# A change to a kernel

A Trainium2 kernel in raw Bass. Each change is traced through the code before it is run; then its result is given, and at the end why.

## The inputs

From the reference program:

~~~python
D_MODEL = 1024
BATCH = 1
SEQ = 1024
DEPTH = 1
CHUNK = 64
POOL_WIDTH = 1024
POOL_WINDOWS = (2, 4, 8, 16)
POOL_GROUPS = len(POOL_WINDOWS)
POOL_GROUP_WIDTH = POOL_WIDTH // POOL_GROUPS
HGRN_WIDTH = 1024
HGRN_EXPAND = 128
HGRN_HEADS = HGRN_WIDTH // HGRN_EXPAND
HGRN_HEAD_V = HGRN_WIDTH // HGRN_HEADS
MIX_WIDTH = POOL_WIDTH + HGRN_WIDTH
IN_WIDTH = 2 * POOL_WIDTH + 4 * HGRN_WIDTH
EPS = 1e-6
MIX_WIDTH_2 = D_MODEL
HEAD_DIM = 64
ATTN_WIDTH = MIX_WIDTH_2 // 2
ATTN_HEADS = ATTN_WIDTH // HEAD_DIM
SGU_WIDTH = MIX_WIDTH_2 - ATTN_WIDTH
SGU_GROUP_DIM = 64
SGU_GROUPS = SGU_WIDTH // SGU_GROUP_DIM
SGU_CHUNK = 128
DILATED_PATTERNS = ((128, 1), (512, 4), (2048, 16))
BLOCK_Q = 128
ROPE_THETA = 500000.0
ROT_DIM = HEAD_DIM // 4
ROT_HALF = ROT_DIM // 2
D_FF = ((8 * D_MODEL // 3 + 255) // 256) * 256
IN_PROJ_WIDTH = 3 * ATTN_WIDTH + 2 * SGU_WIDTH
RMS_EPS = 1e-6
LN_EPS = 1e-5
_drawn_inputs = setup_inputs
def setup_inputs(seed=0):
    out = dict(first_inputs(seed))
    for name, value in second_inputs(seed + 1).items():
        if name != "x":
            out[name + "_2"] = value
    return out
def setup_inputs(seed=0):
    import zlib
    import numpy as np
    out = dict(_drawn_inputs(seed))
    spreads = {}
    factors = {'ada_b': 3.178,
     'pool_scale': 12.975,
     'hgrn_norm_w': 10.055,
     'sgu_ln_gain_2': 6.401,
     'sgu_ln_bias_2': 35.819}
    for name, (base, spread) in spreads.items():
        noise = np.random.default_rng([zlib.crc32(name.encode()), seed]).standard_normal(out[name].shape)
        drawn = base * np.exp(spread * noise) if base else spread * noise
        out[name] = __import__('jax').numpy.asarray(drawn.astype(out[name].dtype))
    for name, factor in factors.items():
        out[name] = (out[name] * factor).astype(out[name].dtype)
    return out
~~~

## The kernel

This version passes the check below. Parts that the changes do not touch are left out, as marked.

~~~python
import math
from contextlib import ExitStack
import numpy as np
import concourse.bass as bass
import concourse.mybir as mybir
F32 = mybir.dt.float32
F32R = mybir.dt.float32r
I32 = mybir.dt.int32
ACT = mybir.ActivationFunctionType
ALU = mybir.AluOpType
AX = mybir.AxisListType
P = 128
D = 1024
S = 1024
KT = D // P
NT = S // P
HALF = 512
PAGE = 1024
HEADS = 8
# ... lines 20 to 23 left out
GROUPS = 4
# ... lines 25 to 42 left out
VEC = [("ada_b", 24), ("norm_pre_w", 8), ("pool_scale", 8), ("hgrn_lower_bounds", 8),
       ("hgrn_norm_w", 1), ("pre_mix_norm_2", 8), ("attn_out_norm_2", 4), ("sgu_out_norm_2", 4),
       ("pre_ffn_norm_2", 8), ("sgu_b_spatial_2", 8)]
VROW, VROWS = {}, 0
for _name, _n in VEC:
    VROW[_name] = VROWS
    VROWS += _n
U_HGRN = 0
U_POOL = U_HGRN + 4 * HEADS
U_OUT = U_POOL + 4 * GROUPS
U_IN2 = U_OUT
U_OUT2 = U_IN2 + 20
U_DOWN = U_OUT2
RAW = 4
# ... lines 57 to 59 left out
OUT = {name: a + 1 for a, name in enumerate(("U2", "U3", "C22", "U4", "C21", "C11", "C12"))}
READ_BY = {"S2": "U2", "S1": "U4", "S3": "U3", "A22": "C21", "A12": "C11", "S4": "C12"}
W_SLOT = {"A11": 0, "S2": 1, "S1": 2, "A12": 3, "S3": 4, "A22": 5, "S4": 6}
X_OF = {"A11": "B11", "S2": "T2", "S1": "T1", "S3": "T3", "A22": "T4", "A12": "B21", "S4": "B22"}
BANK_OF = {name: b for b, name in enumerate(FIRST_PRODUCTS)}
# ... lines 65 to 68 left out
D_OP = {name: a for a, name in enumerate(DOWN)}
# ... lines 70 to 84 left out
O_TAIL = 2
O_BASE = 8
O_LANDED = {"B11": (0, 1), "T2": (0, 2), "T4": (0, 3), "T3": (2, 1), "T1": (2, 2), "B22": (4, 1), "B21": (6, 1)}
# ... lines 88 to 94 stand in the diff
O_S1, O_S2, O_S4 = 4, 12, 34
O_C = {"X": 0, "U2": 4, "U3": 8, "C22": 12, "U4": 16, "C21": 20, "C12": 24, "C11": 28}
O_BANKS = {2: None, 3: "U2", 4: "C22", 5: "C21", 6: "C12"}
# ... lines 98 to 102 left out
Q_POOL = {"T3": 0, "T2": QJ, "T1": 2 * QJ, "S3": 3 * QJ, "S1": 4 * QJ, "T4": 5 * QJ, "S4": 6 * QJ}
# ... lines 104 to 118 left out
C_U, C_G, C_Q, C_F, C_V, C_GH = 0, 8, 16, 24, 32, 40
IN2_BLOCKS = [0, 4, 1, 2, 3]
B_IQ, B_IK, B_IV, B_IU, B_IVS = [IN2_BLOCKS.index(_b) for _b in range(5)]
# ... lines 122 to 128 left out
X_BANKS = 7
KEEP_WARM = 44
ACC_OPS = KT + 1
CHUNK_BUFS = 4
# ... lines 133 to 138 left out
def program(nc, ap):
    ctx = ExitStack()
    with ctx:
        def sb(name, shape, dt=F32):
            return ctx.enter_context(nc.sbuf_tensor(name, shape, dt))
# ... lines 144 to 155 left out
        arena = sb("arena", [P, 27 * PAGE])
        arena_at = nc.sbuf_base - 27 * PAGE * 4
        ident = sb("ident", [P, P])
        ones = sb("ones", [P, P])
# ... lines 160 to 162 left out
        psum = ctx.enter_context(nc.psum_tensor("psum", [P, 8, HALF], F32))
# ... lines 164 to 169 left out
        def page(i, n=1):
            return arena[:, i * PAGE:(i + n) * PAGE]
        def tiles(i, n=NT):
            return page(i, n).rearrange("p (t c) -> p t c", c=PAGE)
# ... lines 174 to 179 left out
        silu_c = st[:, 0:8]
        c_col = silu_c
# ... lines 182 to 185 left out
        lb_tmp = st[:, 48:56]
        ss = st[:, 56:72]
# ... lines 188 to 199 left out
        X0 = 0
        ADA = 8
        ACC = 26
        GATE_W = 25
        VECS, SQUARES = 20, 21
# ... lines 205 to 217 left out
        chunk_w = lambda c: page(ADA + 2 * (c % CHUNK_BUFS), 2).rearrange("p (k c) -> p k c", c=2 * P)
# ... lines 219 to 222 left out
        first_raw_k = lambda s: (first_raw if s < 2 else w_raw)[:, s, :].rearrange("p (k c) -> p k c", c=P)
        gate_part = [page(GATE_W)[:, h * HALF:(h + 1) * HALF] for h in range(2)]
        acc_mm = psum[:, X_BANKS, P:P + 2 * KT]
# ... lines 226 to 311 left out
        raw_in = [sem(f"raw_in{i}") for i in range(RAW)]
        w_rounded, w_ready, w_used = sem("w_rounded"), sem("w_ready"), sem("w_used")
        c_in, const_in, vec_in, pos_in, row_in = sem("c_in"), sem("const_in"), sem("vec_in"), sem("pos_in"), sem("row_in")
        x_in = [sem(f"x_in{t}") for t in range(NT)]
        ada_in = [sem(f"ada_in{i}") for i in range(4)]
        gate_in, gate_acc = [sem(f"gate_in{h}") for h in range(2)], sem("gate_acc")
        ones_set, silu_done, ada_acc, mod_mm, mod_done = (sem("ones_set"), sem("silu_done"), sem("ada_acc"),
                                                          sem("mod_mm"), sem("mod_done"))
        lb_step = sem("lb_step")
        ss_done, ms_done, sqrt_done, rstd_done = sem("ss_done"), sem("ms_done"), sem("sqrt_done"), sem("rstd_done")
        xn_done, tr_full, hi_done, lo_done = sem("xn_done"), sem("tr_full"), sem("hi_done"), sem("lo_done")
# ... lines 323 to 343 left out
        mean_done, var_done, lnorm = sem("mean_done"), sem("var_done"), sem("lnorm")
# ... lines 345 to 359 left out
        b_in = [(s_, 64) for s_ in ada_in] + [(bias_in, 16), (freq_in, FREQ_BASE + 16)]
        b22_taken, t_sum, t_rounded = sem("b22_taken"), sem("t_sum"), sem("t_rounded")
        x_ready = {"T1": sem("t1_ready"), "T2": sem("t2_ready"), "T3": sem("t3_ready"), "T4": sem("t4_ready"),
# ... lines 363 to 365 left out
        tw_in, tw_done, tw_sent = spat_in, s0_done, freq_in
        ob_in = [(c_in, 16), (const_in, 32), (vec_in, 16 * len(VEC)), (gate_in[0], 16 * (KT + 1)), (rc_in, 16), (pw_in, 32), (pos_in, 16)]
        qb_in = {"B11": (c_in, 112), "B12": (const_in, 128), "B22": (rc_in, 48), "B21": (vec_in, 16 * len(VEC) + 64)}
# ... lines 369 to 376 left out
        def landed_b(name, j):
            q, turn = O_LANDED[name]
            s_, base = ob_in[q + (j // 4 if name != "B21" else 0)]
            return s_, base + (32 * turn if name != "B21" else 64)
# ... lines 381 to 383 left out
        w_in_fm, gate_fm, up_fm = fm(ap["w_in"]), fm(ap["w_gate_2"]), fm(ap["w_up_2"])
# ... lines 385 to 389 left out
        def _(sp):
            ada_v = ap["ada_w"][0].rearrange("(k p) n -> k p n", p=P)
            ada_c = ap["ada_w"][0].rearrange("(k p) (a f c) -> a f p k c", p=P, a=3, c=P)
            def load_chunk(c):
                for a in range(2):
                    sp.dma_start(chunk_w(c)[:, :, a * P:(a + 1) * P], ada_c[a][c]).then_inc(ada_in[c % 4], 16)
            def load_x0(t):
                sp.dma_start(tiles(X0)[:, t, :], ap["x"][0, t * P:(t + 1) * P, :]).then_inc(x_in[t], 16)
            def slot_fm(s):
                return w_raw[:, s, :].rearrange("p (k c) -> p k c", c=P)
            def slot_tm(s):
# ... lines 401 to 429 stand in the diff
                load(s, slot_fm(s), w_in_fm[1 + (C_F, C_GH)[s]])
            sp.dma_start(lvl_mask[:], ap["k_level_mask"]).then_inc(const_in, 16)
            sp.dma_start(pos.bitcast(I32), ap["positions_2"][0].rearrange("(t p) -> p t", p=P), allow_slow_non_contiguous=True).then_inc(pos_in, 16)
            def load_head(h, slots=range(4)):
                for s in slots:
                    sp.wait_ge(w_ready, 4 * h + s - 3)
                    load(s, slot_fm(s), w_in_fm[h + (C_F, C_GH, C_V, C_Q)[s]])
            def load_t(h):
                for name in T_NAMES:
                    b = T_OF[name]
                    sp.dma_start(t_page[name], out_w[int(b[1] == "1")][int(b[2] == "2")][:, bass.ds(2 * h, 2), :]).then_inc(tw_in, 16)
            def store_t(h):
                sp.wait_ge(tw_done, 4 * h + 4)
                for name in T_NAMES:
# ... lines 444 to 460 stand in the diff
                if m >= 2:
                    sp.wait_ge(gate_acc, m - 1)
# ... lines 463 to 469 left out
            for i, g in enumerate(G_ORDER):
                for s in range(4):
                    sp.wait_ge(w_ready, U_POOL + 4 * i + s - 3)
                    load(s, slot_fm(s), w_in_fm[2 * g + s // 2 + (C_U, C_G)[s % 2]])
                    if (i, s) == (2, 2):
                        sp.wait_ge(task_full, TASKS * (HEADS - 1) + TASK_O)
# ... lines 476 to 481 left out
            sp.wait_ge(w_used, U_OUT)
            for j in range(0, OJ, 2):
                load_out("B11", j)
            for name in ("T3", "B22"):
                for j in range(0, OJ, 2):
                    load_out(name, j)
            for j in range(0, OJ, 2):
                sp.wait_ge(ob_lo, O_BASE + j + 2)
                load_out("T2", j)
            for j in range(0, OJ, 2):
                sp.wait_ge(ob_lo, O_BASE + OJ + j + 2)
                load_out("T1", j)
# ... lines 494 to 496 left out
            for j in range(0, OJ, 2):
                sp.wait_ge(ob_lo, O_BASE + 2 * OJ + j + 2)
                load_out("T4", j)
            sp.wait_ge(o_ssum, O_BASE + O_POOL["S4"] + OJ)
            for t in T_ORDER:
                sp.dma_start(XO[:, t, :], ap["x"][0, t * P:(t + 1) * P, :]).then_inc(x_in[t], 16)
            sp.wait_ge(o_step, ON - 4)
            for b, blk in enumerate(IN2_BLOCKS):
                for s in range(4):
                    sp.wait_ge(w_ready, U_IN2 + 4 * b + s - 3)
                    load(s, slot_tm(s), w_in2_tm[blk][s])
            sp.wait_ge(w_ready, U_DOWN)
            sp.wait_ge(w_used, U_DOWN)
            for name in ("B12", "B22", "B11", "B21"):
                sp.dma_start(q_tile[name], out2_w[int(name[1] == "1")][int(name[2] == "2")]).then_inc(qb_in[name][0], 16)
            def load_x(t):
                sp.dma_start(XR[:, t, :], x_mid[0][t]).then_inc(x_in[t], 16)
            sp.wait_ge(spilled[0], 16 * NT)
            sp.wait_ge(tr_full, T_BASE[3] + 4)
# ... lines 516 to 590 left out
            for n in range(6, DN):
# ... lines 592 to 598 left out
                if n in (59, 70):
# ... lines 600 to 602 left out
                    for t in range(4):
                        sp.dma_start(x[:, t, :], x_mid[1][t0 + t]).then_inc(x_in[t0 + t], 16)
            for a, t in enumerate(range(NT)):
# ... lines 606 to 609 left out
        def _(pool):
            unit_scale = ones[:].rearrange("p (a n) -> p a n", a=1).to_broadcast([P, KT, P])
            def split(u, s, landed, after, by_act=0):
                c = s % 2
                raw = w_raw[:, s, :]
                pool.wait_ge(raw_in[s], landed)
                if after is not None:
                    pool.wait_ge(*after)
                pool.tensor_tensor(w_hi[:, c, :].rearrange("p (a n) -> p a n", n=P), raw.rearrange("p (a n) -> p a n", n=P),
                                   unit_scale, ALU.mult).then_inc(w_rounded, 1)
                pool.wait_ge(w_rounded, u + (2 * KT - 3 - by_act))
                pool.tensor_tensor(w_lo[:, c, :], raw, w_hi[:, c, :].bitcast(F32), ALU.subtract).then_inc(w_ready, 1)
            TT = pool.tensor_tensor
            for s in range(4):
                pool.wait_ge(raw_in[s], 16)
# ... lines 625 to 631 left out
                pool.wait_ge(w_rounded, 2 * k + 2)
                x = TT(first_lo[:, :, at], w_raw[:, 2:4, at], first_hi[:, :, at].bitcast(F32), ALU.subtract)
                x.then_inc(first_ready, 1) if k < KT - 1 else x.then_inc(w_ready, 2)
# ... lines 635 to 652 stand in the diff
                A11, A12, A21, A22 = [o_raw[x][j] for x in ("A11", "A12", "A21", "A22")]
                if name == "S3":
                    out, x, y, op = o_raw["S3"][j], A21, A11, ALU.subtract
# ... lines 656 to 667 left out
            pool.wait_ge(w_used, U_OUT)
            pool.wait_ge(o_done, HEADS)
# ... lines 670 to 691 left out
            for s in range(4):
                split(U_IN2 + 4 + s, s, 16 * (U_IN2 // 4) + 32, (w_used, U_IN2 + (1, 2, 5, 6)[s]), 4)
            with pool.Fori(U_IN2 // 4 + 2, U_DOWN // 4) as i:
                for s in range(4):
                    split(4 * i + s, s, 16 * i + 16, (w_used, 4 * i + s - 1), 4)
            def q_sum(name, j):
                A11, A12, A21, A22, S3 = [q_raw[x][:, j, :] for x in ("A11", "A12", "A21", "A22", "S3")]
                B11, B12, B22, B21, T2, T1 = [q_tile[x][:, j, :] for x in ("B11", "B12", "B22", "B21", "T2", "T1")]
                if name == "T3":
                    out, x, y, op = B12, B12, B22, ALU.subtract
                elif name == "T2":
                    pool.wait_ge(o_ssum, Q_POOL0 + Q_POOL["T3"] + j + 1)
                    out, x, y, op = T2, B11, B12, ALU.subtract
                elif name == "T1":
                    pool.wait_ge(o_ssum, Q_POOL0 + Q_POOL["T2"] + j + 1)
                    out, x, y, op = T1, B22, T2, ALU.subtract
# ... lines 708 to 714 left out
                elif name == "T4":
                    pool.wait_ge(ob_lo, Q_BLO + j + 1)
                    pool.wait_ge(o_ssum, Q_POOL0 + Q_POOL["T1"] + j + 1)
# ... lines 718 to 746 left out
            for s in range(2):
                pool.wait_ge(raw_in[s], 16 * (U_DOWN // 4 + 1))
            pool.wait_ge(tr_full, T_BASE[4])
# ... lines 750 to 761 left out
            for q, name in enumerate(FIRST_PRODUCTS):
                if q == 4:
                    pool.wait_ge(tr_full, T_BASE[4] + KT)
# ... lines 765 to 773 left out
            for k in range(4):
                pool.wait_ge(t_rounded, 12 + k + 1)
                TT(x_lo["T4"][:, k, :], r21[:, k, :], x_hi["T4"][:, k, :].bitcast(F32), ALU.subtract).then_inc(x_ready["T4"], 1)
# ... lines 777 to 790 left out
        def _(pe):
# ... lines 792 to 814 left out
            def transposes(n, src, order=range(KT), ready=None):
                ring = T_SLOTS[n]
                for a, k in enumerate(order):
# ... lines 818 to 824 left out
                    mm.then_inc(tr_full, 1)
# ... lines 826 to 828 left out
            def transpose_half(n, half, ks, src=None):
                for k in ks:
# ... lines 831 to 836 left out
                    mm.then_inc(tr_full, 1)
# ... lines 838 to 848 left out
            x0 = tiles(X0)
            def x_transposes(half):
                for k in range(KT):
# ... lines 852 to 854 left out
                    for a in range(4):
                        t = 4 * half + a
# ... lines 857 to 874 stand in the diff
            def first_k(u, half, k):
                wh, wl = [x[:, k * P:(k + 1) * P] for x in first_weights(u)]
# ... lines 877 to 881 left out
            pe.wait_ge(ones_set, 1)
            for _ in range(KEEP_WARM):
                pe.matmul(psum[:, X_BANKS, 0:P], ones[:], ones[:], start=True, stop=True)
            pe.wait_ge(const_in, 16)
            pe.wait_ge(xn_done, 4)
# ... lines 887 to 895 stand in the diff
                fm_unit(j % 2, out).then_inc(w_used, 1)
            def blocks128(x, i):
# ... lines 898 to 947 left out
            def task_ms(h):
                pe.wait_ge(sq_done, h + 1)
                for half in range(2):
                    mm = pe.matmul(psum[:, 4 + half, :], ones[:], page(B_SQ)[:, half * HALF:(half + 1) * HALF], start=True, stop=True)
# ... lines 952 to 977 left out
            for k in range(KT):
# ... lines 979 to 986 left out
                for u in range(3):
                    for half in range(2):
                        mm = first_k(u, half, k)
                    if k == KT - 1:
                        mm.then_inc(w_used, 1)
                first_k(3, 0, k)
            pe.wait_ge(mod_done, 2 * KT + 1)
            for k in range(KT):
                mm = first_k(3, 1, k)
            mm.then_inc(w_used, 1)
            def gate_rows():
# ... lines 998 to 1001 left out
                mm.then_inc(mod_mm, 1)
            def z_half(it, j, half):
# ... lines 1004 to 1009 left out
                if half:
                    mm.then_inc(w_used, 1)
# ... lines 1012 to 1014 left out
            def pool_slot(g, j):
                if j % 2 == 0:
                    pe.wait_ge(pu_done, 2 * g + j // 2) if g or j else pe.wait_ge(vt_done, HEADS)
                else:
                    pe.wait_ge(pg_done, 2 * g + j // 2) if g or j > 1 else pe.wait_ge(q_done, HEADS)
# ... lines 1020 to 1022 left out
            def pool_mix(g):
# ... lines 1024 to 1027 left out
                for dt in range(2):
                    if g:
                        pe.wait_ge(pmix_done, 2 * g + dt - 1)
                    else:
                        pe.wait_ge(o1_done if dt == 0 else ln_done, HEADS)
                    if g == GROUPS - 2 and dt == 1:
                        pe.wait_ge(mod_done, 2 * KT + 2)
# ... lines 1035 to 1040 left out
            def pool_half(j, half):
# ... lines 1042 to 1045 left out
                if half:
                    mm.then_inc(w_used, 1)
# ... lines 1048 to 1189 left out
            def q_transpose(k):
                for t in range(NT):
                    mm = pe.transpose(blocks128(two_banks(Q_SLOT[k]), t), (att_o, u_b)[k // 4][:, t, (k % 4) * P:(k % 4 + 1) * P], ident[:])
                mm.then_inc(tr_full, 1)
# ... lines 1194 to 1249 left out
            def b_transpose(k):
                if k >= 2:
                    pe.wait_ge(x_ready["B22"], k - 1)
                for e in range(2):
# ... lines 1254 to 1256 left out
                    mm.then_inc(tr_full, 1)
# ... lines 1258 to 1288 left out
            def gu_pair(i):
                for q, name in enumerate(PRODUCTS):
# ... lines 1291 to 1298 left out
            with pe.Fori(1, FT) as i:
# ... lines 1300 to 1331 left out
        def _(act):
            A = act.activation
            def copy(out, in_):
                return A(out, in_, ACT.Copy)
# ... lines 1336 to 1345 stand in the diff
            def take_hi(n, mul=None, order=range(KT)):
                for a, k in enumerate(order):
                    act.wait_ge(tr_full, T_BASE[n] + a + 1)
# ... lines 1349 to 1353 left out
            def take_hi_half(n, half, mul):
                for k in range(KT):
                    act.wait_ge(tr_full, T_BASE[n] + KT * (1 - half) + k + 1)
                    A(h_hi[:, k, half * HALF:(half + 1) * HALF], psum[:, half_bank(n, half) + k % 4, :], ACT.Identity,
                      scale=mul(k)).then_inc(hi_done, 1)
# ... lines 1359 to 1366 stand in the diff
                A(q, q, ACT.Sqrt).then_inc(sqrt_done, 1)
            def xt_copy(half, k):
                i = x_turn(half, k)
                act.wait_ge(tr_full, i + 1)
                copy(spare_lo[:, k, half * HALF:(half + 1) * HALF], psum[:, i % X_BANKS, :]).then_inc(xt_act, 1)
            def first_round(k):
# ... lines 1373 to 1383 stand in the diff
            act.wait_ge(rstd_done, 2)
            for t in (2, 3):
                A(tiles(X0)[:, t, :], tiles(X0)[:, t, :], ACT.Identity, scale=rstd[:, t:t + 1]).then_inc(xn_done, 1)
# ... lines 1387 to 1390 left out
            for s in range(4):
                act.wait_ge(raw_in[s], 16)
            first_round(0)
            first_round(1)
            for k in range(KT):
                act.wait_ge(mod_done, 2 * k + 3)
# ... lines 1397 to 1407 left out
            A(lb_tmp, lb_tmp, ACT.Exp).then_inc(silu_done, 1)
# ... lines 1409 to 1416 left out
            def front(it, z0):
                act.wait_ge(w_used, z0 + 1)
# ... lines 1419 to 1421 left out
            def gate_sig(it):
                act.wait_ge(w_used, 4 * it + 2)
# ... lines 1424 to 1432 left out
            def take_q(it, z0, slot=1):
                act.wait_ge(w_used, z0 + 4)
# ... lines 1435 to 1437 left out
            def take_v(it, z0, slot=0):
                act.wait_ge(w_used, z0 + 3)
# ... lines 1440 to 1453 left out
            def o_squares(h):
                act.wait_ge(task_full, TASKS * h + TASK_O)
                A(page(B_SQ), two_banks(3), ACT.Square).then_inc(sq_done, 1)
# ... lines 1457 to 1487 left out
            def pool_in(g, j):
                act.wait_ge(w_used, U_POOL + 4 * g + j + 1)
# ... lines 1490 to 1497 left out
            act.wait_ge(fc_done, HEADS)
# ... lines 1499 to 1524 left out
            def take_b11(mul, ks):
                for k in ks:
                    act.wait_ge(tr_full, T_BASE[4] + k + 1)
# ... lines 1528 to 1530 left out
            def take_b22(mul):
                take_p1(0, 0)
                act.wait_ge(spilled_a, 16 * 4)
                for k in range(4):
                    act.wait_ge(tr_full, T_BASE[4] + KT + 2 * k + 2)
# ... lines 1536 to 1542 left out
                for k in range(4):
                    act.wait_ge(t_sum, 4 * k + 4)
                    copy(x_hi["T4"][:, k, :], r21[:, k, :]).then_inc(t_rounded, 1)
# ... lines 1546 to 1556 left out
            def out_square(name, t, i, col_, e=0):
# ... lines 1558 to 1560 left out
                A((page(24)[:, 0:HALF], JUNK3)[e], o_c[name][:, t, :], ACT.Square, accum_out=ss[:, col_:col_ + 1]).then_inc(ysq_done, 1)
            def out_root(r, e=0):
                act.wait_ge(ms_done, M_RES[e] + r + 1)
                q = ms_pair[r % 2][:, (2 if r in (2, 5) else 0):(2 if r in (0, 3) else 4)]
                A(q, q, ACT.Sqrt).then_inc(sqrt_done, 1)
# ... lines 1566 to 1569 left out
            def out_x(pair, e=0):
                x = (XO, XR)[e]
                for a, t in enumerate(PAIRS[pair]):
                    act.wait_ge(res_done, NT * e + 2 * pair + a + 1)
                    act.wait_ge(ss_done, (NT, 32)[e] + 2 * pair + a)
                    A(page(25), x[:, t, :], ACT.Square, accum_out=ss[:, t:t + 1]).then_inc(ss_done, 1)
                    act.dma_start(x_mid[e][t], x[:, t, :]).then_inc(spilled_a if e and pair < 2 else spilled[e], 16)
            act.wait_ge(w_used, U_OUT)
            act.wait_ge(w_ready, U_OUT)
            act.wait_ge(o_done, HEADS)
# ... lines 1580 to 1604 left out
            def in2_round(s):
# ... lines 1606 to 1609 left out
                act.wait_ge(raw_in[s], 16 * (U_IN2 // 4) + 16)
# ... lines 1611 to 1628 left out
            act.wait_ge(tr_full, T_BASE[2])
            act.wait_ge(ss_done, 16)
# ... lines 1631 to 1641 left out
            def gelu(b, dst, kw):
                for a, t in enumerate(T_ORDER):
                    if a < NT - 1:
                        act.wait_ge(in2_full, 7 * b + a + 1)
                    else:
                        act.wait_ge(w_used, U_IN2 + 4 * b + 4)
                    A(dst[:, t, :], psum[:, t, :], ACT.Gelu, **kw(t)).then_inc(in2_free, 1)
            gelu(B_IVS, vs_b, lambda t: {"accum_out": sums[:, t:t + 1]})
# ... lines 1650 to 1656 stand in the diff
            act.wait_ge(spat_full, 1)
            copy(page(SPAT_T), two_banks(0)).then_inc(spat_tr, 1)
            take_hi(2)
# ... lines 1660 to 1666 left out
            def mix_square(x, i, t, col_):
                act.wait_ge(ss_done, 16 + i)
                A(JUNK3, x[:, t, :], ACT.Square, accum_out=ss[:, col_:col_ + 1]).then_inc(ss_done, 1)
            for n in range(N + 2):
                if n >= 2:
                    pt_copy(n - 2)
                if n < N:
                    w = (n // AH + 1) * P
                    act.wait_ge(s_moved, n + 1)
                    A(probs[n % 4][:, 0:w], probs[n % 4][:, 0:w], ACT.Exp, scale=-1.0, bias=neg_max[:, n % 8:n % 8 + 1],
                      accum_out=den_[:, n:n + 1]).then_inc(p_done, 1)
# ... lines 1678 to 1688 left out
            def q_raw_copy(k):
                act.wait_ge(tr_full, T_BASE[3] + Q_ORDER.index(k) + 1)
                A(spare[:, k, :], two_banks(Q_SLOT[k]), ACT.Identity, scale=cols[:, VROW["attn_out_norm_2"] + k:VROW["attn_out_norm_2"] + k + 1]).then_inc(hi_done, 2)
# ... lines 1692 to 1702 left out
            def q_hi_b(n, name, j):
                if n >= 4:
                    act.wait_ge(o_step, Q_STEP + n - 3)
                x = {"P7": "T3", "P6": "T2", "P5": "T1", "P4": "T4"}.get(name)
# ... lines 1707 to 1767 left out
            def round_next(i, par, name):
                if name == "A11":
                    for u in range(2):
                        act.wait_ge(raw_in[2 * (1 - par) + u], 8 * i + (16 * (U_DOWN // 4 + 1) + 8 * par))
# ... lines 1772 to 1778 left out
            def round_b(n):
# ... lines 1780 to 1782 left out
                elif name == "P1" and j < 8:
                    act.wait_ge(raw_in[j // 2], 16 * (U_DOWN // 4 + FT // 2 + 1))
# ... lines 1785 to 1817 left out
            def square(y, t, col_, ready, i):
                act.wait_ge(sums_out, OUT0 + ready)
                act.wait_ge(ysq_done, 32 + i)
                A(h_lo[:, 7, 0:HALF], y[:, t, :], ACT.Square, accum_out=ss[:, col_:col_ + 1]).then_inc(ysq_done, 1)
            def token_root(i, t):
                act.wait_ge(ms_done, M_RES[2] + i + 1)
                A(ms[:, t:t + 1], ms[:, t:t + 1], ACT.Sqrt).then_inc(sqrt_done, 1)
# ... lines 1825 to 1842 left out
        def _(dve):
# ... lines 1844 to 1853 left out
            def take_lo(n, mul=None, order=range(KT)):
                for a, k in enumerate(order):
# ... lines 1856 to 1868 left out
            dve.memset(ones[:], 1.0).then_inc(ones_set, 1)
            def small_vectors():
                dve.wait_ge(mod_mm, 1)
                dve.tensor_copy(cols[:], psum[:, X_BANKS, 0:VROWS]).then_inc(mod_done, 1)
                dve.wait_ge(mod_done, 1)
            def lower_bounds():
                TT(lb_tmp, col("hgrn_lower_bounds", 0, 8), col("hgrn_lower_bounds", 0, 8), ALU.subtract).then_inc(lb_step, 1)
                dve.wait_ge(silu_done, 2)
                dve.reciprocal(lb, lb_tmp).then_inc(lb_step, 1)
                dve.wait_ge(lb_step, 2)
                TT(lb_tmp, lb_tmp, lb, ALU.mult).then_inc(lb_step, 1)
                dve.wait_ge(lb_step, 3)
# ... lines 1881 to 1888 stand in the diff
                dve.reciprocal(rstd[:, 4 * half:4 * half + 4], ms[:, 4 * half:4 * half + 4]).then_inc(rstd_done, 1)
                dve.wait_ge(rstd_done, M_NORM[1 - half] + 1)
            def x_scale(t):
                TS(tiles(X0)[:, t, :], tiles(X0)[:, t, :], rstd[:, t:t + 1], None, ALU.mult).then_inc(xn_done, 1)
            def xt_copy(half, k):
                i = x_turn(half, k)
# ... lines 1895 to 1901 stand in the diff
                    acc = chunk_acc(c, k % 2)
                    if k < 2:
                        TS(acc, w[:, k, :], silu_c[:, k:k + 1], None, ALU.mult).then_inc(ada_acc, 1)
                    else:
                        dve.wait_ge(ada_acc, base + k - 1)
                        STT(acc, w[:, k, :], silu_c[:, k:k + 1], acc, ALU.mult, ALU.add).then_inc(ada_acc, 1)
                dve.wait_ge(ada_acc, base + KT)
                TT(chunk_acc(c, 0), chunk_acc(c, 0), chunk_acc(c, 1), ALU.add).then_inc(ada_acc, 1)
            def chunk_shift(c):
                dve.wait_ge(mod_mm, c + 2)
                by_chunk = lambda x: x.rearrange("p (a k) -> p k a", a=2)[:, c, :]
                TT(by_chunk(mod), acc_mm[:, 2 * c:2 * c + 2], by_chunk(col("ada_b", 0, 16)), ALU.add).then_inc(mod_done, 1)
                dve.wait_ge(mod_done, 2 * c + 2)
                STT(mul_a[:, c:c + 1], mod[:, 8 + c:9 + c], 1.0, col("norm_pre_w", c), ALU.add, ALU.mult).then_inc(mod_done, 1)
# ... lines 1916 to 1938 stand in the diff
                chunk_shift(k)
                if k + 1 < KT:
                    chunk_sum(k + 1)
# ... lines 1942 to 1945 left out
            def gate_g(it):
                dve.wait_ge(gsig_done, it + 1)
                m = arena[:, bass.ds((MIX + 8 + it) * PAGE, PAGE)]
# ... lines 1949 to 1957 left out
            def decay_sums(it):
                dve.wait_ge(lf_done, it + 1)
                for c in range(NT):
                    x = dve.tensor_tensor_scan(b_chunks[:, c, :], ones[:], b_chunks[:, c, :], 0.0, ALU.mult, ALU.add)
# ... lines 1962 to 2108 left out
            def gate_sum(m):
# ... lines 2110 to 2114 left out
                if k == 0:
                    TS(acc, gate_part[h], silu_c[:, 0:1], None, ALU.mult).then_inc(gate_acc, 1)
                elif k < KT:
                    STT(acc, gate_part[h], silu_c[:, k:k + 1], acc, ALU.mult, ALU.add).then_inc(gate_acc, 1)
                else:
                    TT(acc[0:1, :], acc[0:1, :], gate_part[h][0:1, :], ALU.add).then_inc(gate_acc, 1)
            def gate_rows():
                dve.wait_ge(mod_mm, KT + 2)
                dve.wait_ge(row_in, 32)
                TT(gate_row, two_banks(3), page(NPOST), ALU.mult).then_inc(mod_done, 1)
# ... lines 2125 to 2148 left out
            def take_b22(mul):
                for k in range(4):
                    b12, b22 = [psum[:, 4 + (2 * k + e) % 4, :] for e in range(2)]
                    dve.wait_ge(tr_full, T_BASE[4] + KT + 2 * k + 2)
# ... lines 2153 to 2193 left out
            def first_half(t0, n_sq, e=0):
                dve.wait_ge(ysq_done, 16 * e + n_sq)
                TS(ms_half0[:, t0:t0 + 4], ss[:, t0:t0 + 4], 1.0 / D, EPS, ALU.mult, ALU.add).then_inc(sum_done, 1)
            def out_ms(r, y, x, e=0):
# ... lines 2198 to 2203 left out
                if x is not None:
                    dve.wait_ge(ss_done, (NT, 32)[e] + 2 * x + 2)
# ... lines 2206 to 2208 left out
            def out_rstd(r, y, x, e=0):
# ... lines 2210 to 2217 left out
                if y is not None:
                    for a, t in enumerate(PAIRS[y]):
                        dve.wait_ge(x_in[t], 16 * (e + 2))
                        dve.wait_ge(ycp_done, 16 * e + 8 * (y // 2) + 4 + 2 * (y % 2) + a + 1)
                        STT(X[:, t, :], Y[:, t, :], rs[:, a:a + 1], X[:, t, :], ALU.mult, ALU.add).then_inc(res_done, 1)
            dve.wait_ge(o_done, HEADS)
# ... lines 2224 to 2284 left out
            dve.wait_ge(tr_full, T_BASE[2])
# ... lines 2286 to 2313 left out
            rstep(TS(ang2, ang, math.pi / 2, None, ALU.add))
            wrapped(ang2)
            assert steps_r[0] == ROPE_STEPS
# ... lines 2317 to 2323 stand in the diff
                    x = TS(vs_b[:, t, :], vs_b[:, t, :], mean[:, t:t + 1], rstd[:, t:t + 1], ALU.add, ALU.mult)
                x.then_inc(lnorm, 1)
                dve.wait_ge(lnorm, 1)
# ... lines 2327 to 2330 left out
            def in2_copy(b, dst, scale):
                if b == 0:
                    dve.wait_ge(spilled[0], 16 * NT)
                for a, t in enumerate(T_ORDER):
                    if a < NT - 1:
                        dve.wait_ge(in2_full, 7 * b + a + 1)
                    else:
                        dve.wait_ge(w_used, U_IN2 + 4 * b + 4)
# ... lines 2339 to 2362 left out
            def spatial(g):
                dve.wait_ge(sgu_full, g + 1)
                ug = u_b[:, :, g * DH:(g + 1) * DH]
                STT(ug, psum[:, 1 + 2 * (g % 2), :].rearrange("p (t c) -> p t c", c=DH), col("sgu_b_spatial_2", g), ug,
# ... lines 2367 to 2380 left out
            for n in range(AH * NT):
# ... lines 2382 to 2392 left out
                if n == N_SGU_NORM - 2:
                    dve.wait_ge(ss_done, 16 + NT)
# ... lines 2395 to 2401 left out
            def q_raw_copy(k):
                dve.wait_ge(tr_full, T_BASE[3] + Q_ORDER.index(k) + 1)
                TS(spare[:, k, :], two_banks(Q_SLOT[k]), cols[:, VROW["attn_out_norm_2"] + k:VROW["attn_out_norm_2"] + k + 1], None, ALU.mult).then_inc(lo_done, 2)
# ... lines 2405 to 2439 left out
            dve.wait_ge(ss_done, 16 + 2 * NT)
# ... lines 2441 to 2508 left out
            def sum_next(i, par, name):
                A11, A12, A21, A22 = [a_raw(x, 1 - par) for x in ("A11", "A12", "A21", "A22")]
                if name == "S1":
                    for u in range(2):
                        dve.wait_ge(raw_in[2 * (1 - par) + u], 8 * i + (16 * (U_DOWN // 4 + 1) + 8 * par))
# ... lines 2514 to 2518 left out
                dve.wait_ge(gw_ready, NPR * i + (order.index(name) + 1))
# ... lines 2520 to 2730 left out
~~~

## The check

Each version is built for the chip and then run in the instruction-level simulator with its race detector on. The run must end, and the outputs must be finite and agree with the reference within bounds. A version can fail by a data race, a semaphore race, a deadlock, NaN or inf, wrong values, a read of memory that it has not written, or a refusal by the build. The simulator fills memory that was never written with NaN and refuses most reads of bytes that still belong to an earlier tile. The race detector takes semaphore waits and drains, with what follows from them, as order. Queue order serves between TensorE's matmuls and transposes, except in the row-tile case below; on another engine it does not order a compute instruction's write after an earlier compute instruction's read, whatever the distance. It also counts as data races, when nothing orders them, two engines on one PSUM bank and 32-partition quadrant, reads included; two matmuls from different row tiles of one tiling mode into one bank and quadrant; and two Pool instructions in which different Q7 cores both read or both write the same 16 partitions, the cores being counted from each operand's start partition. A wait on an engine's compute instruction covers its earlier compute instructions. Most reads of SBUF or PSUM bytes last written under another tensor's name are refused, padding included.

## Change 1, to the kernel above

~~~diff
--- before.py
+++ after.py
@@ -88,7 +88,8 @@
 O_TILE = {"P1": "B11", "P7": "T3", "P6": "T2", "P5": "T1", "P4": "T4", "P3": "B22", "P2": "B21"}
 T_GROUPS = OJ // 2
 T_NAMES = ["T3", "T2", "T1", "T4"]
-T_PAGES = {"T3": 0, "T2": 13, "T1": 14, "T4": 15}
+T_PAGES = {"T3": 0, "T2": 26, "T1": 14, "T4": 15}
+T_HEAD = 2
 T_OF = {"T3": "B12", "T2": "B11", "T1": "B22", "T4": "B21"}
 S0_BASE, SPAT_BASE, FREQ_BASE = 4 * T_GROUPS, 64 * T_GROUPS, 64 * T_GROUPS
 O_POOL = {"S3": 0, "S1": OJ, "S2": 2 * OJ, "S4": 3 * OJ}
@@ -401,29 +402,20 @@
                 return w_raw[:, s, :].rearrange("p (k c) -> p k c", c=HALF)
             def load(s, dst, src):
                 sp.dma_start(dst, src).then_inc(raw_in[s], 16)
+            sp.dma_start(c_col, ap["c"].rearrange("a (k p) -> p (a k)", p=P), allow_slow_non_contiguous=True).then_inc(c_in, 16)
             for t in (4, 6, 0, 2):
                 load_x0(t)
-            sp.dma_start(c_col, ap["c"].rearrange("a (k p) -> p (a k)", p=P), allow_slow_non_contiguous=True).then_inc(c_in, 16)
-            for name, n in VEC:
-                r = VROW[name]
-                src = ap[name]
-                src = src[0] if len(src.shape) > 2 else src
-                if name == "sgu_b_spatial_2":
-                    flat = src
-                else:
-                    flat = src.rearrange("a (r c) -> (a r) c", c=P)
-                sp.dma_start(arena[r:r + n, VECS * PAGE:VECS * PAGE + P], flat).then_inc(vec_in, 16)
-            for c in range(3):
+            load_chunk(0)
+            for s, c in enumerate((C_F, C_GH, C_V, C_Q)):
+                load(s, first_raw_k(s)[:, 0:KT // 2, :], w_in_fm[c][:, 0:KT // 2, :])
+            for c in range(1, 3):
                 load_chunk(c)
             for s, c in enumerate((C_F, C_GH, C_V, C_Q)):
                 sp.wait_ge(raw_in[s], 16)
                 sp.dma_start(first_raw_k(s)[:, KT // 2:, :], w_in_fm[c][:, KT // 2:, :]).then_inc(lnrow_in, 16)
             load_chunk(3)
             for c in range(CHUNK_BUFS, KT):
-                if c == CHUNK_BUFS:
-                    sp.wait_ge(mod_mm, 2)
-                else:
-                    sp.wait_ge(ada_acc, ACC_OPS * (c - CHUNK_BUFS))
+                sp.wait_ge(ada_acc, ACC_OPS * (c - CHUNK_BUFS + 1))
                 load_chunk(c)
             for s in range(2):
                 sp.wait_ge(first_ready, 1)
@@ -444,17 +436,17 @@
                     sp.dma_start(out_t[name][:, bass.ds(2 * h, 2), :], t_page[name]).then_inc(tw_sent, 16)
                 sp.wait_ge(tw_sent, 64 * h + 64)
             load_head(1, range(2, 4))
-            sp.wait_ge(ada_acc, ACC_OPS * (KT - 1))
-            sp.wait_ge(tr_full, 2 * KT)
+            for h in range(2, T_HEAD + 1):
+                load_head(h)
             load_t(0)
-            with sp.Fori(2, T_GROUPS + 1) as h:
-                load_head(h)
-                store_t(h - 2)
-                load_t(h - 1)
-            load_head(T_GROUPS + 1, range(1))
+            with sp.Fori(1, T_GROUPS) as i:
+                load_head(i + T_HEAD)
+                store_t(i - 1)
+                load_t(i)
+            load_head(T_GROUPS + T_HEAD, range(1))
             store_t(T_GROUPS - 1)
-            load_head(T_GROUPS + 1, range(1, 4))
-            with sp.Fori(T_GROUPS + 2, HEADS) as h:
+            load_head(T_GROUPS + T_HEAD, range(1, 4))
+            for h in range(T_GROUPS + T_HEAD + 1, HEADS):
                 load_head(h)
             def load_gate(m):
                 k, h = m // 2, m % 2
@@ -635,18 +627,21 @@
             pool.wait_ge(ones_set, 1)
             def t_sum_ahead(i, name):
                 if name == "T3":
-                    pool.wait_ge(tw_in, 64 * i)
+                    pool.wait_ge(tw_in, 64 * i + 64)
                 else:
-                    pool.wait_ge(tw_done, 4 * i - 4 + T_NAMES.index(name))
+                    pool.wait_ge(tw_done, 4 * i + T_NAMES.index(name))
                 x, y = {"T3": ("T3", "T1"), "T2": ("T2", "T3"), "T1": ("T1", "T2"), "T4": ("T2", "T4")}[name]
                 x, y = t_page[x], t_page[y]
                 TT(t_page[name], x, y, ALU.subtract).then_inc(tw_done, 1)
-            with pool.Fori(1, T_GROUPS + 1) as i:
+            with pool.Fori(1, T_HEAD) as i:
                 for s in range(4):
                     split(4 * i + s, s, 16 * i + 16, (w_used, 4 * i + s - 1))
+            with pool.Fori(0, T_GROUPS) as i:
+                for s in range(4):
+                    split(4 * i + (4 * T_HEAD + s), s, 16 * i + 16 * (T_HEAD + 1), (w_used, 4 * i + (4 * T_HEAD + s - 1)))
                     for name in (["T3"], ["T2"], ["T1", "T4"], [])[s]:
                         t_sum_ahead(i, name)
-            with pool.Fori(T_GROUPS + 1, U_OUT // 4) as i:
+            with pool.Fori(T_GROUPS + T_HEAD, U_OUT // 4) as i:
                 for s in range(4):
                     split(4 * i + s, s, 16 * i + 16, (w_used, 4 * i + s - 1))
             def a_sum(name, j):
@@ -857,18 +852,10 @@
                         mm = pe.transpose(psum[:, i % X_BANKS, a * P:(a + 1) * P], x0[:, t, k * P:(k + 1) * P], ident[:])
                     mm.then_inc(tr_full, 1)
             def chunk_sums(c):
-                pe.wait_ge(ada_acc, ACC_OPS * c)
-                pe.wait_ge(mod_done, 2 * c)
+                pe.wait_ge(ada_acc, ACC_OPS * (c + 1))
+                pe.wait_ge(mod_done, max(2 * c, 1))
                 for a in range(2):
                     mm = pe.matmul(acc_mm[:, 2 * c + a:2 * c + a + 1], chunk_acc(c, 0)[:, a * P:(a + 1) * P], ones[:, 0:1], start=True, stop=True)
-                mm.then_inc(mod_mm, 1)
-            def first_chunk_sums():
-                pe.wait_ge(ada_in[0], 32)
-                pe.wait_ge(silu_done, 1)
-                pe.wait_ge(mod_done, 1)
-                for a in range(2):
-                    for k in range(KT):
-                        mm = pe.matmul(acc_mm[:, a:a + 1], chunk_w(0)[:, k, a * P:(a + 1) * P], silu_c[:, k:k + 1], start=(k == 0), stop=(k == KT - 1))
                 mm.then_inc(mod_mm, 1)
             def first_weights(u):
                 return [x[:, u % 2, :] for x in ((w_hi, w_lo) if u < 2 else (first_hi, first_lo))]
@@ -887,9 +874,9 @@
             x_transposes(1)
             pe.wait_ge(vec_in, 16 * len(VEC))
             pe.transpose(psum[:, X_BANKS, 0:VROWS], arena[0:VROWS, VECS * PAGE:VECS * PAGE + P], ident[0:VROWS, 0:VROWS]).then_inc(mod_mm, 1)
-            first_chunk_sums()
             pe.wait_ge(xn_done, NT)
             x_transposes(0)
+            chunk_sums(0)
             V, KD, ATTN, SST = page(B_V), page(B_KD), page(B_ATT), page(B_S)
             def z_unit(u, j, out):
                 pe.wait_ge(w_ready, u + 1)
@@ -1336,10 +1323,19 @@
             for t in (5, 7, 1, 3):
                 act.dma_start(tiles(X0)[:, t, :], ap["x"][0, t * P:(t + 1) * P, :]).then_inc(x_in[t], 16)
             act.dma_start(ident[:], ap["k_ident"]).then_inc(const_in, 16)
-            for s, c in enumerate((C_F, C_GH, C_V, C_Q)):
-                act.dma_start(first_raw_k(s)[:, 0:KT // 2, :], w_in_fm[c][:, 0:KT // 2, :]).then_inc(raw_in[s], 16)
+            for name, n in VEC:
+                r = VROW[name]
+                src = ap[name]
+                src = src[0] if len(src.shape) > 2 else src
+                if name == "sgu_b_spatial_2":
+                    flat = src
+                else:
+                    flat = src.rearrange("a (r c) -> (a r) c", c=P)
+                act.dma_start(arena[r:r + n, VECS * PAGE:VECS * PAGE + P], flat).then_inc(vec_in, 16)
             act.wait_ge(c_in, 16)
             A(silu_c, c_col, ACT.Silu).then_inc(silu_done, 1)
+            act.wait_ge(ones_set, 1)
+            A(lb_tmp, ones[:, 0:8], ACT.Sqrt)
             def root(m):
                 act.wait_ge(ms_done, m + 1)
                 A(ms, ms, ACT.Sqrt).then_inc(sqrt_done, 1)
@@ -1359,8 +1355,8 @@
             def x_square(i, t):
                 act.wait_ge(x_in[t], 16)
                 if i:
-                    act.wait_ge(ss_done, i)
-                A(page(SQUARES), tiles(X0)[:, t, :], ACT.Square, accum_out=ss[:, t:t + 1]).then_inc(ss_done, 1)
+                    act.wait_ge(ss_done, 2 * i)
+                A(page(SQUARES), tiles(X0)[:, t, :], ACT.Square, accum_out=ss[:, t:t + 1]).then_inc(ss_done, 2)
             def x_root(half):
                 act.wait_ge(ms_done, M_NORM[1 - half] + 1)
                 q = ms[:, 4 * half:4 * half + 4]
@@ -1373,11 +1369,11 @@
                 at = slice(k * P, (k + 1) * P)
                 copy(w_hi[:, :, at], first_raw[:, :, at]).then_inc(w_rounded, 1)
                 copy(first_hi[:, :, at], w_raw[:, 2:4, at]).then_inc(w_rounded, 1)
-            for i, t in enumerate((4, 5, 6, 7)):
+            for i, t in enumerate((4, 5)):
                 x_square(i, t)
             x_root(1)
-            for i, t in enumerate((0, 1, 2, 3)):
-                x_square(4 + i, t)
+            for i, t in enumerate((0, 1)):
+                x_square(2 + i, t)
             x_root(0)
             for k in (1, 3):
                 xt_copy(1, k)
@@ -1650,7 +1646,7 @@
             act.wait_ge(mean_done, 1)
             for t in range(NT):
                 if t:
-                    act.wait_ge(var_done, t)
+                    act.wait_ge(var_done, 4 + t)
                 A(JUNK3, vs_b[:, t, :], ACT.Square, bias=mean[:, t:t + 1], accum_out=ss[:, t:t + 1]).then_inc(var_done, 1)
             root(M_LN)
             gelu(B_IU, u_b, lambda t: {})
@@ -1881,8 +1877,14 @@
                 TT(lb, lb_tmp, lb_tmp, ALU.subtract).then_inc(lb_step, 1)
                 dve.wait_ge(lb_step, 4)
                 TS(one_lb, lb, -1.0, 1.0, ALU.mult, ALU.add).then_inc(lb_step, 1)
+            def x_square(i, t):
+                dve.wait_ge(x_in[t], 16)
+                if i >= 2:
+                    dve.wait_ge(var_done, i - 1)
+                dve.tensor_tensor_reduce(page(16 + i % 2), tiles(X0)[:, t, :], tiles(X0)[:, t, :], 1.0, 0.0, ALU.mult, ALU.add, ss[:, t:t + 1]).then_inc(var_done, 1)
             def x_stats(half):
                 dve.wait_ge(ss_done, 4 * (2 - half))
+                dve.wait_ge(var_done, 2 * (2 - half))
                 TS(ms[:, 4 * half:4 * half + 4], ss[:, 4 * half:4 * half + 4], 1.0 / D, EPS, ALU.mult, ALU.add).then_inc(ms_done, 1)
             def x_rstd(half):
                 dve.wait_ge(sqrt_done, M_NORM[1 - half] + 1)
@@ -1895,7 +1897,7 @@
                 dve.wait_ge(tr_full, i + 1)
                 dve.tensor_copy(spare_lo[:, k, half * HALF:(half + 1) * HALF], psum[:, i % X_BANKS, :]).then_inc(xt_dve, 1)
             def chunk_sum(c):
-                base = ACC_OPS * (c - 1)
+                base = ACC_OPS * c
                 dve.wait_ge(ada_in[c % 4], 32 * (c // 4 + 1))
                 w = chunk_w(c)
                 for k in range(KT):
@@ -1916,23 +1918,28 @@
             def low_part(k):
                 dve.wait_ge(hi_done, 2 * k + 2)
                 TT(h_lo[:, k, :], page(WHOLE[k % 2]), h_hi[:, k, :].bitcast(F32), ALU.subtract).then_inc(lo_done, 2)
+            for i, t in enumerate((6, 7)):
+                x_square(i, t)
             x_stats(1)
             x_rstd(1)
             for t in (4, 5, 6, 7):
                 x_scale(t)
+            for i, t in enumerate((2, 3)):
+                x_square(2 + i, t)
             x_stats(0)
             for k in (0, 2):
                 xt_copy(1, k)
-            small_vectors()
             x_rstd(0)
             for t in (0, 1):
                 x_scale(t)
             for k in (4, 6):
                 xt_copy(1, k)
+            small_vectors()
+            dve.wait_ge(silu_done, 1)
+            chunk_sum(0)
             chunk_shift(0)
             for k in (1, 3, 5, 7):
                 xt_copy(0, k)
-            dve.wait_ge(silu_done, 1)
             chunk_sum(1)
             low_part(0)
             for k in range(1, KT):
@@ -2317,7 +2324,7 @@
             def vs_norm():
                 dve.wait_ge(in2_free, NT * (B_IVS + 1))
                 TS(mean, sums, -1.0 / ATT, None, ALU.mult).then_inc(mean_done, 1)
-                dve.wait_ge(var_done, NT)
+                dve.wait_ge(var_done, 4 + NT)
                 stats(M_LN, ss[:, 0:8], ATT, LN_EPS)
                 dve.wait_ge(lnrow_in, 96)
                 for t in range(NT):
~~~

### Trace

1. The hunks in order.
   - Constants: T2's staging page goes 13 to 26; T_HEAD = 2 is new.
   - SP prologue: `c_col` goes first; the VEC loads leave; the first weight halves arrive on `raw_in`; chunk reloads wait on `ada_acc` only.
   - SP heads: two waits before `load_t(0)` are removed; the T groups move one head later.
   - Pool: `t_sum_ahead` counts from 0; the split loop is cut in three.
   - PE: `first_chunk_sums` is removed; `chunk_sums(0)` runs after `x_transposes(0)`.
   - ACT: VEC loads arrive; a dummy Sqrt goes into `lb_tmp`; four squares remain, each adding 2 to `ss_done`.
   - `vs_norm` waits on `var_done` gain 4.
   - DVE: four squares into pages 16 and 17, `chunk_sum(0)`, new order.

2. SP prologue. `load(s, first_raw_k(s)[:, 0:KT // 2, :], ...)` gives `raw_in[s]` 16, as the ACT loads did, so head 1 still lands at 32. The second halves stay on `lnrow_in`. VEC still gives `vec_in` 16 each, and PE waits `16 * len(VEC)`. `c_in` still gets 16.

3. Do chunk counts agree? One `chunk_sum` adds 8 products and one sum, 9, which is ACC_OPS. With `base = ACC_OPS * c`, chunk 0 ends at 9, chunk 1 at 18 and chunk 7 at 72. PE waits `ACC_OPS * (c + 1)`: 9, 18, 72. SP reloads c = 4 at 9, after chunk 0 is read, and c = 7 at 36, after chunk 3. Inside the sum, k = 2 waits base + 1, which is the k = 0 write to the same accumulator; k = 7 waits base + 6, the k = 5 write. All agree.

4. PSUM bank 7. The VEC transpose takes `mod_mm` to 1; `chunk_sums(0)` takes it to 2, and `chunk_shift(0)` waits c + 2 = 2. `chunk_sums(0)` waits `max(2 * c, 1)` = 1, the increment of `small_vectors`' copy, so PE cannot write bank 7 while DVE reads `cols` from it. `chunk_sums(1)` waits 2, the `mod` add of shift 0 that reads the bank. No collision here.

5. Can the new PE order deadlock? DVE does `chunk_shift(0)` before its half-0 copies k = 1, 3, 5, 7; the shift now needs PE past all of `x_transposes(0)`. Banks are `i % X_BANKS` with 7 banks, and half 1 goes first. Turns 8 to 14 need turns 1 to 7, all half 1; DVE's share (2, 4, 6) is copied before `small_vectors`. Turn 15 needs turn 8, half 0 k = 0, which is not in DVE's list and so belongs to ACT, whose queue there does not wait on `chunk_shift(0)` in the printed lines. `xn_done` reaches 8 from DVE's six scales and ACT's two, all earlier. The exact bank waits and ACT's remaining copies are left out, but no bank owed by a late DVE copy is needed. The cycle does not close.

6. Squares on ACT. i = 0, 1 give `ss_done` 2, 4; i = 2, 3 wait 4, 6 and end at 8. `x_stats` waits 4 and then 8. The total is still 8, which later `NT`-based waits expect.

7. Squares on DVE. Calls i = 0..3 handle tiles 6, 7, 2, 3 and write pages 16, 17, 16, 17. i = 2 waits `var_done` 1 and i = 3 waits 2, so each overwrite is ordered. `x_stats` waits 2 and then 4, covering the `ss` columns it reads. Tile 6 is scaled in place after that wait, so write after read is ordered. Tiles 2 and 3 are scaled by ACT after `rstd_done` 2, later on DVE than the squares. Inputs and outputs are fp32 SBUF with the same start partition, so the two-input quadrant hazard in the Trainium skill's Vector page does not arise. The builder's signature for `tensor_tensor_reduce` is not printed.

8. Who else holds pages 16 and 17 this early? The lines naming `first_raw`, `first_hi`, `first_lo` and WHOLE are left out. `first_hi`, written by ACT after `rstd_done` 2, and `first_lo`, made from it, would be ordered after the squares. Only a raw buffer filled at the start would conflict, and no printed line places it there.

9. `var_done` gets 4 from DVE and then 8 from ACT. ACT's first increment follows `mean_done`, a DVE increment after all four, so `4 + t` and `4 + NT` can be met only by the intended increments.

10. The dummy Sqrt has no increment and writes `lb_tmp`. Does DVE's write in `lower_bounds` race it? DVE first waits `ss_done` 4, posted by later ACT instructions; that wait covers the earlier Sqrt. `ones` is guarded by `ones_set`. Closed.

11. Removed waits before `load_t(0)`. SP now passes `load_head(2)`, whose last wait is `w_ready` 4*2+3-3 = 8. That is split u = 7, which waited `w_used` 6. PE reaches `w_used` 4 only after `mod_done` 17, so all eight shifts are done; chunk 7's pages 14 and 15 are read, accumulator page 26 (ACC) is read by PE, and the transposes of page 0 are earlier on PE. The old two waits are implied.

12. T loop. Pool's group i splits units 8 + 4i + s at landed 16i + 48: head 2 at 48, head 3 at 64, head 5 at 96, which match the loads. T3 waits `tw_in` 64i + 64, that is 64 for group 0 and 256 for group 3. T2, T1, T4 wait 4i + 1, 2, 3. SP's i = 1 stores group 0 after `tw_done` 4, waits `tw_sent` 64 and reloads. The omitted OJ is taken as 8, hence 4 groups. `load_head(6, range(1))` waits `w_ready` 21, the split of u = 20, which precedes group 3's T3 in Pool's code; `store_t(3)` waits 16, which head 5's loaded slots allow. Then head 6's slots 1 to 3 and head 7 follow. No cycle; each head is loaded once.

13. Does the longer T span hit the gate outputs? `gate_g(it)` writes page MIX + 8 + it; MIX is left out, and 0 fits the old stop before head 5 with page 13. Page 14 then falls to it = 6, after `w_used` 26, hence after split u = 25 and head 6 slot 1, loaded after `tw_sent` 256. Page 13 would be hit by it = 5, which explains the move to 26.

14. Page 26 during heads 2 to 5: after step 11 its adaLN use is over. The gate pass's loads follow `store_t(3)` on SP. Whether a head-task buffer sits at 26 is decided by left-out lines, and no printed line shows one.

15. Weighing: every printed count and order closes. The riskiest new access is T2's load into page 26, closed against its previous user by `w_ready` 8 and PE's `mod_done` 17. The remaining doubt is the hidden page map for 16, 17 and 26, with no shown fault. The forecast is a pass.

Verdict before the run: it passes the check (chance of passing: 77 in 100).

### Result

The version passed the check. It also gave the right result on a Trainium2 chip.

## Why change 1 passed

A near version deadlocked:

~~~text
DeadlockException: Deadlock detected!
simulate(): machine quiescent with 20 timeline(s) still parked — deadlock:
  core 0 I-1140: parked on SemWait { wait: SyncWait { sync_type: semaphore, id: 188, ant_name: Some("sp_hi"), wait_mode: sem_ge_imm, wait_value: Some(100), wait_reg: None }, receive_overhead_ns: 35 }
  core 0 I-11865: parked on SemWait { wait: SyncWait { sync_type: semaphore, id: 188, ant_name: Some("sp_hi"), wait_mode: sem_ge_imm, wait_value: Some(99), wait_reg: None }, receive_overhead_ns: 7 }
[cut]
~~~

From that version to this one:

~~~diff
--- before.py
+++ after.py
@@ -1356,6 +1356,6 @@
                 act.wait_ge(x_in[t], 16)
                 if i:
-                    act.wait_ge(ss_done, i)
-                A(page(SQUARES), tiles(X0)[:, t, :], ACT.Square, accum_out=ss[:, t:t + 1]).then_inc(ss_done, 1)
+                    act.wait_ge(ss_done, 2 * i)
+                A(page(SQUARES), tiles(X0)[:, t, :], ACT.Square, accum_out=ss[:, t:t + 1]).then_inc(ss_done, 2)
             def x_root(half):
                 act.wait_ge(ms_done, M_NORM[1 - half] + 1)
@@ -1884,5 +1884,5 @@
                 dve.tensor_tensor_reduce(page(16 + i % 2), tiles(X0)[:, t, :], tiles(X0)[:, t, :], 1.0, 0.0, ALU.mult, ALU.add, ss[:, t:t + 1]).then_inc(var_done, 1)
             def x_stats(half):
-                dve.wait_ge(ss_done, 2 * (2 - half))
+                dve.wait_ge(ss_done, 4 * (2 - half))
                 dve.wait_ge(var_done, 2 * (2 - half))
                 TS(ms[:, 4 * half:4 * half + 4], ss[:, 4 * half:4 * half + 4], 1.0 / D, EPS, ALU.mult, ALU.add).then_inc(ms_done, 1)
~~~

The change halves ACT's squares from eight to four, while later code still counts `ss_done` from the old total: `act.wait_ge(ss_done, 16 + i)`, `(NT, 32)[e] + 2 * pair + a`, `dve.wait_ge(ss_done, 16 + NT)`. Four increments of 1 would leave every later value 4 short. The line that keeps it right is `.then_inc(ss_done, 2)`: four squares give 2, 4, 6, 8, so the total is again 8, and `2 * i` and `4 * (2 - half)` follow the new step.

The near version differs only in those lines: it adds 1 per square and waits `2 * (2 - half)`. Its prologue agrees with itself and ends at 4. The first printed later use, `out_x` with e = 0, pair = 0, a = 0, then waits for 8 with its own increment behind that wait, so likely ACT parks there. The message names only `sp_hi` waits for 100 and 99, on a semaphore whose code is not printed; these are likely downstream. The cut list does not show the `ss_done` wait itself.

The rule comes from the code: a semaphore counted cumulatively must keep its total when some increments leave, or its later waits must shift. `var_done` is handled the other way, with 4 added to its later waits.

The trace in hindsight. Step 6 decided it: "The total is still 8, which later `NT`-based waits expect" is the point on which the near version fails, though no single later wait was traced there. Recounted, 2, 4, 6, 8 and the waits 4 and 8 hold; so do the chunk counts 9 to 72, `w_ready` 8 and the `tw_in` values 64 and 256. 

Steps 8 and 14 left the page map of 16, 17 and 26 open, step 7 the signature of `tensor_tensor_reduce`, and step 5 the bank waits; step 12 took OJ as 8 and step 13 took MIX as 0. The pass settles that the simulator finds no fault in these. The chip run adds a right result, without proving the absence of a race.

To carry over. When a change removes or moves some increments of a semaphore that later code counts cumulatively, recount its total at the end of the changed part against a later wait with a fixed base, and either keep the total or shift those waits.
